# A change to a kernel

A Trainium2 kernel in raw Bass. Each change is traced through the code before it is run; then its result is given, and at the end why.

## The inputs

From the reference program:

~~~python
D_MODEL = 1024
BATCH = 1
SEQ = 512
DEPTH = 2
PLE_DIM = 256
HEAD_DIM = 64
N_Q_HEADS = 16
N_KV_HEADS = 4
Q_PER_KV = N_Q_HEADS // N_KV_HEADS
WINDOW = 128
BLOCK = 128
ROPE_THETA = 10000.0
ATT_Q = N_Q_HEADS * HEAD_DIM
ATT_KV = N_KV_HEADS * HEAD_DIM
RW_HEADS = 16
RW_HEAD = 64
RW_DIM = RW_HEADS * RW_HEAD
DECAY_RANK = 64
ICLR_RANK = 64
GATE_RANK = 160
RW_SHIFT_COLS = 3 * RW_DIM + DECAY_RANK + ICLR_RANK + GATE_RANK
D_IN = ATT_Q + 2 * ATT_KV + RW_SHIFT_COLS + 2 * D_MODEL
FFN_DIM = 2816
CONV_W = 3
NORM_EPS = 1e-6
GN_EPS = 64e-5
GRID_W = 64
CTX_LEN = 256
N_MIXERS = 3
Q_BLOCK = 128
ROPE_BASE = 10000.0
DIFF_DH = 64
DIFF_HEADS = D_MODEL // (2 * DIFF_DH)
GQA_DH = 128
GQA_HEADS = D_MODEL // GQA_DH
GQA_KV_HEADS = max(GQA_HEADS // 4, 1)
GQA_GROUP = GQA_HEADS // GQA_KV_HEADS
GLA_HEADS = 4
GLA_DK = D_MODEL // 2
GLA_DV = D_MODEL
GLA_DK_H = GLA_DK // GLA_HEADS
GLA_DV_H = GLA_DV // GLA_HEADS
GLA_GATE_RANK = 16
GLA_TAU = 16.0
GLA_CHUNK = 64
def setup_inputs(seed=0):
    out = dict(first_inputs(seed))
    for name, value in second_inputs(seed + 1).items():
        if name != "x":
            out[name + "_2"] = value
    return out
def setup_inputs(seed=0):
    import zlib
    import numpy as np
    out = dict(_drawn_inputs(seed))
    spreads = {}
    factors = {'att_sinks': 4.557,
     'rw_gn_b': 5.147,
     'conv_b': 4.876,
     'ctx_2': 3.694,
     'ada_b_2': 8.0,
     'norm1_g_2': 8.0,
     'norm2_g_2': 8.0,
     'diff_q_norm_2': 8.0,
     'diff_k_norm_2': 8.0,
     'diff_lambda_q1_2': 64.0,
     'diff_lambda_k1_2': 64.0,
     'diff_lambda_q2_2': 8.0,
     'diff_lambda_k2_2': 8.0,
     'diff_subln_2': 8.0,
     'gqa_q_norm_2': 8.0,
     'gqa_k_norm_2': 8.0}
    for name, (base, spread) in spreads.items():
        noise = np.random.default_rng([zlib.crc32(name.encode()), seed]).standard_normal(out[name].shape)
        drawn = base * np.exp(spread * noise) if base else spread * noise
        out[name] = jnp.asarray(drawn.astype(out[name].dtype))
    for name, factor in factors.items():
        out[name] = (out[name] * factor).astype(out[name].dtype)
    return out
~~~

## The kernel

This version passes the check below. Parts that the changes do not touch are left out, as marked.

~~~python
import itertools
import numpy as np
import concourse.bass as bass
import concourse.mybir as mybir
F32 = mybir.dt.float32
F32R = mybir.dt.float32r
I32 = mybir.dt.int32
ALU = mybir.AluOpType
ACT = mybir.ActivationFunctionType
AX_X = mybir.AxisListType.X
P = 128
D = 1024
DT = D // P
S = 512
# ... lines 15 to 29 left out
PIECE = 8
# ... lines 31 to 38 left out
SEG1 = [(0, S)]
SEG2 = [(0, S), (S, CTX)]
BIG = 44160
A1, TMP, TF = 10240, 30720, 25600
# ... lines 43 to 59 left out
CONST = {}
# ... lines 61 to 65 left out
    CONST[_n] = _at
    _at += _w
NCONST = _at
# ... lines 69 to 88 left out
    def take(self, k):
        base = self.n
        self.n += k
        return base
# ... lines 93 to 105 left out
        self.squares, self.sqm, self.spread = prog.s_sq.take(DT), prog.s_sqm.take(DT), prog.s_rsq.take(1)
        self.var, self.root = prog.s_var.take(1), prog.s_root.take(1)
class Prog:
    def __init__(self, nc, a):
        self.nc, self.a = nc, a
        self.T, self.V, self.A, self.G = nc.tensor, nc.vector, nc.scalar, nc.gpsimd
        self.views = {}
        self.ring = nc.alloc_sbuf_tensor("ring", [P, TURN, P], F32)
        self.hi = [nc.alloc_sbuf_tensor(f"whi{i}", [P, PIECE * P], F32R) for i in range(2)]
        self.lo = [nc.alloc_sbuf_tensor(f"wlo{i}", [P, PIECE * P], F32R) for i in range(2)]
        self.con = nc.alloc_sbuf_tensor("con", [P, NCONST], F32)
        self.tab = nc.alloc_sbuf_tensor("tab", [P, 2, S], F32)
# ... lines 118 to 133 left out
        self.s_st_x, self.s_ld_x, self.s_st_m, self.s_ld_m = sem("st_x"), sem("ld_x"), sem("st_m"), sem("ld_m")
        self.s_st_h, self.s_ld_h, self.s_out = sem("st_h"), sem("ld_h"), sem("st_out")
# ... lines 136 to 154 left out
    def view(self, name, at, *shape, dt=F32):
        n = int(np.prod(shape))
        assert at + n <= BIG, (name, at, shape)
        if name in self.views:
            assert self.views[name][1:] == (at, shape), name
        else:
            t = self.nc.alloc_sbuf_tensor_at(name, [P, *shape], dt, offset=self.big_at + 4 * at)
            self.views[name] = (t, at, shape)
        return self.views[name][0]
    def c(self, name, w=128):
        return self.con[:, CONST[name]:CONST[name] + w]
    def p1(self, name, j=0, w=1):
        return self.par[:, COLS1[name] + j:COLS1[name] + j + w]
# ... lines 168 to 170 left out
    def vdone(self):
        self.V.wait_ge(self.s_vq.h, self.s_vq.n)
    def vq(self, i):
        i.then_inc(self.s_vq.h, 1)
        self.s_vq.n += 1
# ... lines 176 to 180 left out
    def fence(self, T_waits=True):
        end = self.s_fence.take(4) + 4
        self.T.drain().then_inc(self.s_fence.h, 1)
        self.V.drain().then_inc(self.s_fence.h, 1)
        self.A.drain().then_inc(self.s_fence.h, 1)
        self.G.drain().then_inc(self.s_fence.h, 1)
# ... lines 187 to 217 left out
    def act_cuts(self, last):
        while self.act_cut <= last:
            k = self.act_cut
            p = self.piece_of[k]
            slot = p % SLOTS
            self.A.wait_ge(self.s_full[slot].h, 16 * (p // SLOTS + 1))
            if k >= 2:
                self.A.wait_ge(self.s_mm.h, self.cut_end[k - 2])
            raw = self.ring[:, slot * PIECE:(slot + 1) * PIECE, :].rearrange("p a b -> p (a b)")
            self.A.copy(self.hi[k % 2][:], raw).then_inc(self.s_cut_hi.h, 1)
            self.act_cut += 1
    def dve_cuts(self, last):
        while self.dve_cut <= last:
            k = self.dve_cut
            slot = self.piece_of[k] % SLOTS
            raw = self.ring[:, slot * PIECE:(slot + 1) * PIECE, :].rearrange("p a b -> p (a b)")
            self.V.wait_ge(self.s_cut_hi.h, k + 1)
            self.V.tensor_tensor(self.lo[k % 2][:], raw, self.hi[k % 2][:].bitcast(F32),
                                 ALU.subtract).then_inc(self.s_cut_lo.h, 1)
            self.dve_cut += 1
# ... lines 238 to 257 left out
    def column(self, steps, xh, xl, segs, banks, ready=None):
        for q in range(len(steps)):
            if ready:
                ready(q)
            self.column_step(steps, q, xh, xl, segs, banks)
    def column_step(self, steps, q, xh, xl, segs, banks):
        T, ps = self.T, self.ps
        last = q == len(steps) - 1
        hi, lo = self.halves_of(steps[q])
        for (c0, cw), b in zip(segs, banks):
            T.matmul(ps[:, b, 0:cw], hi, xh(q, c0, cw), start=q == 0, stop=False, skip_group_check=True)
            T.matmul(ps[:, b, 0:cw], hi, xl(q, c0, cw), start=False, stop=False, skip_group_check=True)
        for (c0, cw), b in zip(segs, banks):
            m = T.matmul(ps[:, b, 0:cw], lo, xh(q, c0, cw), start=False, stop=last, skip_group_check=True)
        m.then_inc(self.s_mm.h, 1)
    def two_columns(self, cols, xh, xl, segs, banks_of, ready):
        for c, q in PAIR:
            if c == 0:
                ready(q)
# ... lines 277 to 290 left out
    def stat_sum(self, st, j):
        T, w = self.T, st.w
        T.wait_ge(self.s_sq.h, st.squares + j + 1)
        for g in range(4):
            m = T.matmul(self.ps[32 * g:32 * g + 32, st.bank, 0:w], self.c("ones_d", 32),
                         st.sq[j % 2][:, g * w:(g + 1) * w], start=j == 0, stop=j == DT - 1, skip_group_check=True)
        m.then_inc(self.s_sqm.h, 1)
    def stat_spread(self, st, banks):
        T, w = self.T, st.w
        T.wait_ge(self.s_root.h, st.root + 1)
        for g in range(4):
            one = CONST["ident"] + 32 * g
            pick = self.con[:, one:one + 1].to_broadcast([P, P])
            ends = sorted({g * w, (g + 1) * w, *([S] if g * w < S < (g + 1) * w else [])})
            for c0, c1 in zip(ends, ends[1:]):
# ... lines 306 to 312 stand in the diff
        def pe():
            for j in sums:
                self.stat_sum(st, j)
            self.stat_spread(st, banks)
            yield
        def act():
            for j in squares:
                if ready:
# ... lines 321 to 326 stand in the diff
                    i = A.copy(hi[:, j, 0:wd], dst[:, j, 0:wd])
                else:
                    for si, (c0, cw) in enumerate(segs):
                        i = A.activation(hi[:, j, c0:c0 + cw], dst[:, j, c0:c0 + cw], ACT.Identity, bias=shift(j, si))
                i.then_inc(self.s_nhi.h, 1)
            yield
        def lower(j):
            V.wait_ge(self.s_nhi.h, b_hi + j + 1)
            if shift is None:
                i = V.tensor_tensor(lo[:, j, 0:wd], dst[:, j, 0:wd], hi[:, j, 0:wd].bitcast(F32), ALU.subtract)
            else:
                for si, (c0, cw) in enumerate(segs):
                    i = V.scalar_tensor_tensor(lo[:, j, c0:c0 + cw], dst[:, j, c0:c0 + cw], shift(j, si),
                                               hi[:, j, c0:c0 + cw].bitcast(F32), ALU.add, ALU.subtract)
# ... lines 341 to 346 stand in the diff
                    i = V.scalar_tensor_tensor(dst[:, j, c0:c0 + cw], self.X[:, j, c0:c0 + cw], gain(j, si),
                                               ps[:, banks[si], 0:cw], ALU.mult, ALU.mult)
                i.then_inc(self.s_normed.h, 1)
                if j >= 1:
                    lower(j - 1)
            lower(DT - 1)
            yield
        go(pe(), act(), dve())
        return b_lo
    def add_normed(self, Z, gain, st, sums, pe_first=None, pe_last=None, act_last=None, dve_pair=None):
        V, G, ps = self.V, self.G, self.ps
        b_zn, b_add, b_adv = self.s_zn.take(DT), self.s_xadd.take(DT // 2), self.s_xadv.take(DT // 2)
        def pe():
            for j in sums:
                self.stat_sum(st, j)
# ... lines 362 to 372 left out
        def dve():
            self.stat_inverse(st)
            V.wait_ge(self.s_rsq.h, st.spread + 1)
            for j in range(0, DT, 2):
                for i in (j + 1, j):
                    V.scalar_tensor_tensor(Z[:, i, :], Z[:, i, :], gain(i), ps[:, st.bank, :], ALU.mult,
                                           ALU.mult).then_inc(self.s_zn.h, 1)
                V.wait_ge(self.s_zn.h, b_zn + j + 2)
                V.tensor_tensor(self.X[:, j, 0:S], self.X[:, j, 0:S], Z[:, j, :], ALU.add).then_inc(self.s_xadv.h, 1)
# ... lines 382 to 384 left out
        def pool():
            for j in range(1, DT, 2):
                G.wait_ge(self.s_zn.h, b_zn + j)
                G.tensor_tensor(self.X[:, j, 0:S], self.X[:, j, 0:S], Z[:, j, :], ALU.add).then_inc(self.s_xadd.h, 1)
# ... lines 389 to 396 left out
    def halves(self, n, raw, hi, lo, ready=None):
        b_hi, b_lo = self.s_hhi.take(n), self.s_hlo.take(n)
        def act():
            for j in range(n):
                if ready:
                    ready(j)
                self.A.copy(hi(j), raw(j)).then_inc(self.s_hhi.h, 1)
            yield
        def dve():
            for j in range(n):
                self.V.wait_ge(self.s_hhi.h, b_hi + j + 1)
                self.V.tensor_tensor(lo(j), raw(j), hi(j).bitcast(F32), ALU.subtract).then_inc(self.s_hlo.h, 1)
# ... lines 409 to 411 left out
    def dense(self, cols, xh, xl, segs, banks_of, free, ready=None, pe_tick=None, act_tick=None,
# ... lines 413 to 424 left out
        def act():
            self.act_cuts(min(first + 1, self.ahead(first)))
            for n, steps in enumerate(cols):
                for st in steps:
                    if st.at + st.n == PIECE:
                        self.act_cuts(self.ahead(st.cut) if hold is None else min(hold, self.ahead(st.cut)))
# ... lines 431 to 433 left out
        def dve():
            self.dve_cuts(min(first + 1, self.ahead(first)))
            for n, steps in enumerate(cols):
                for st in steps:
                    if st.at + st.n == PIECE:
                        self.dve_cuts(self.ahead(st.cut) if hold is None else min(hold, self.ahead(st.cut)))
# ... lines 440 to 442 left out
        def pool():
            for n, steps in enumerate(cols):
# ... lines 445 to 448 left out
    def columns(self, n_out, kt, paired=False):
        steps = self.plan(n_out * kt)
        cols = [steps[n * kt:(n + 1) * kt] for n in range(n_out)]
        if paired:
            assert kt == PIECE and steps[0].at == 0
            base = steps[0].value
            for i, (c, q) in enumerate(PAIR):
# ... lines 456 to 459 left out
    def hybrid_sems(self):
# ... lines 461 to 474 left out
        self.s_knn, self.s_bonv = sem("kk_normed"), sem("bonus")
        self.s_pc = sem("chunk_decay")
        self.s_sp, self.s_sx, self.s_sa, self.s_sv, self.s_sg2 = ([sem(f"scan_{e}{g}") for g in range(2)]
                                                       for e in ("pe", "px", "act", "dve", "pool"))
        self.s_ymean, self.s_ysub, self.s_ysq, self.s_ysum = sem("y_mean"), sem("y_sub"), sem("y_sq"), sem("y_sum")
        self.s_rv1, self.s_rv2, self.s_rv = sem("rv_var"), sem("rv_root"), sem("rv")
        self.s_yspr, self.s_ynorm, self.s_yaff = sem("y_spread"), sem("y_normed"), sem("y_affine")
        self.s_ld_g2, self.s_g2mm, self.s_ld_w2, self.s_w2mm = sem("ld_g2"), sem("g2_mm"), sem("ld_w2"), sem("w2_mm")
        self.s_kdone = sem("k_scaled")
        self.s_ybon, self.s_ygate = sem("y_bonus"), sem("y_gated")
        self.s_z, self.s_u, self.s_conv, self.s_gelu = sem("z_copied"), sem("u_copied"), sem("conv"), sem("gelu")
        self.s_glu, self.s_pgate, self.s_ple = sem("glu"), sem("ple_gate"), sem("ple")
        self.s_emb = sem("embedded")
    def hybrid(self, layer, added):
        T, V, A, G = self.T, self.V, self.A, self.G
# ... lines 490 to 499 stand in the diff
        h = self.view("h", 6144, DT, S)
# ... lines 501 to 508 stand in the diff
            A.dma_start(self.par[:, 0:NC1], self.a["par1"][layer]).then_inc(self.s_par.h, 16)
            self.s_par.take(16)
        A.dma_start(self.h_spill.ap(), h[:]).then_inc(self.s_st_h.h, 16)
        self.s_st_h.take(16)
        A.dma_start(self.x_spill.ap(), self.X[:, :, 0:S]).then_inc(self.s_st_x.h, 16)
        self.s_st_x.take(16)
        A.dma_start(self.X[:, :, S:S + P], self.a["w2a2"][layer]).then_inc(self.s_ld_w2.h, 16)
        self.s_ld_w2.take(16)
        hh = lambda q, c0, cw: h_hi[:, q, c0:c0 + cw]
        hl = lambda q, c0, cw: h_lo[:, q, c0:c0 + cw]
        made = self.query_key_value(hh, hl, h_hi, h_lo, b_lo)
        T.wait_ge(self.s_par.h, self.s_par.n)
        V.wait_ge(self.s_par.h, self.s_par.n)
        A.wait_ge(self.s_par.h, self.s_par.n)
        G.wait_ge(self.s_par.h, self.s_par.n)
# ... lines 524 to 526 left out
        if layer == L - 1:
            self.load_tables("tab64")
        A.dma_start(self.m_spill.ap(), self.view("m", A1 + 12288, DT, S)[:]).then_inc(self.s_st_m.h, 16)
# ... lines 530 to 532 left out
        b_lo = self.recurrence_out(layer)
        return self.layer_embedding(layer, *self.conv_ffn(layer, b_lo))
    def query_key_value(self, hh, hl, h_hi, h_lo, b_lo):
        T, V, A, G, ps = self.T, self.V, self.A, self.G, self.ps
        q_, kk = self.view("q", A1, DT, S), self.view("k", A1 + 8192, 2, S)
        vt = self.view("vt", A1 + 9216, 4, 256)
        raw, t1, t2 = ([self.view(f"{n}{i}", A1 + 14336 + (2 * x + i) * S, S) for i in range(2)]
                       for x, n in enumerate(("q_raw", "q_t1", "q_t2")))
        cos, sin = self.tab[:, 0, :], self.tab[:, 1, :]
# ... lines 542 to 548 left out
        kdup, b_kd = self.view("k_dup", A1 + 10240, 4, S), self.s_kd.take(8)
        dst = lambda n: q_[:, n, :] if n < DT else kk[:, n - DT, :]
# ... lines 551 to 568 left out
        def turn(n):
# ... lines 570 to 573 left out
            V.tensor_tensor(dst(n), t1[n % 2][:], t2[n % 2][:], ALU.add).then_inc(self.s_roped.h, 1)
# ... lines 575 to 582 left out
        def ready(q):
            T.wait_ge(self.s_nlo.h, b_lo + q + 1)
        go(*self.dense(cols, hh, hl, SEG1, lambda n: [n % 4], free, ready, pe_tick, act_tick, dve_tick, pool_tick, True))
        def pe():
            rot(n_out - 1)
            T.wait_ge(self.s_raw_c.h, b_raw + n_out)
            for q, st in enumerate(rows):
                hi, lo = self.halves_of(st)
# ... lines 591 to 621 left out
    def window_attention(self, hh, hl, roped, k_doubled, v_copied):
        T, V, A, G, ps, sml = self.T, self.V, self.A, self.G, self.ps, self.sml
# ... lines 624 to 691 left out
        def pe_gate(i):
            j, part = divmod(i, 2)
            if part == 0 and j >= 1:
                T.wait_ge(self.s_gate.h, b_gate + j)
            for q in range(4 * part, 4 * part + 4):
                st = cols[j][q]
                hi, lo = self.halves_of(st)
# ... lines 699 to 715 left out
        def act_gate(i):
            j, part = divmod(i, 2)
# ... lines 718 to 721 left out
        def dve_gate(i):
            j, part = divmod(i, 2)
            if part:
                self.dve_cuts(self.ahead(cols[j][-1].cut))
        def dve_low(g):
            V.wait_ge(self.s_hhi.h, b_ohi + g + 1)
            V.tensor_tensor(o_lo[:, 2 * g:2 * g + 2, :], o_[:, 2 * g:2 * g + 2, :],
                            o_hi[:, 2 * g:2 * g + 2, :].bitcast(F32), ALU.subtract).then_inc(self.s_hlo.h, 1)
        def act():
            A.wait_ge(self.s_st_h.h, self.s_st_h.n)
            self.act_cuts(min(cols[0][0].cut + 1, self.ahead(cols[0][0].cut)))
            for it in range(N + 3):
                if it < N:
                    i, lo = it % 2, 256 - width(steps[it][0])
# ... lines 736 to 763 left out
        def dve():
            self.dve_cuts(min(cols[0][0].cut + 1, self.ahead(cols[0][0].cut)))
            for it in range(N + 3):
                if it < N:
                    n, g = steps[it]
                    i, kw, lo = it % 2, width(n), 256 - width(n)
# ... lines 770 to 775 left out
                    V.tensor_tensor(Sb[i][:, 2:4, lo:256], heads(bank(it, 1))[:, :, lo:256], band,
                                    ALU.add).then_inc(self.s_msk.h, 1)
# ... lines 778 to 786 left out
                    V.tensor_tensor(es, sink, mx, ALU.subtract).then_inc(self.s_es.h, 1)
# ... lines 788 to 804 left out
        def pool():
            for it in range(N):
                kw, lo = width(steps[it][0]), 256 - width(steps[it][0])
# ... lines 808 to 821 left out
    def recurrence_operands(self, hh, hl):
        T, V, A, G, ps, sml = self.T, self.V, self.A, self.G, self.ps, self.sml
# ... lines 824 to 840 left out
        part = [(None, n) for n in range(3)] + [(1, j) for j in range(DT)] + [(0, 0)]
# ... lines 842 to 857 left out
        def pe_low(j):
            T.wait_ge(self.s_low.h, b_low + 1)
            if j == 0:
                T.wait_ge(self.s_ld_w2.h, self.s_ld_w2.n)
# ... lines 862 to 909 left out
        def act_tick(n, value):
# ... lines 911 to 923 left out
            if 3 <= n < 3 + DT:
                j = n - 3
                A.wait_ge(self.s_w2mm.h, b_wm + j + 1)
                A.activation(AT[:, j, :], ps[:, 3, :], ACT.Sigmoid, bias=self.p1("w0", j)).then_inc(self.s_sg.h, 1)
                A.activation(BB[:, j, :], ps[:, 4, :], ACT.Sigmoid, bias=self.p1("a0", j)).then_inc(self.s_ia.h, 1)
            if 4 <= n < 4 + DT:
# ... lines 930 to 933 left out
                A.activation(sq[j % 2][:], K[:, j, :], ACT.Square, scale=self.p1("k_k", j)).then_inc(self.s_ksq.h, 1)
# ... lines 935 to 939 left out
        def dve_first(j):
# ... lines 941 to 947 left out
            V.tensor_scalar(kf[i][:], BB[:, j, :], self.p1("k_a", j), ka1[:, j:j + 1], ALU.mult,
                            ALU.add).then_inc(self.s_kf.h, 1)
# ... lines 950 to 965 left out
        def dve_tick(n, value):
            if n < N:
                V.wait_ge(self.s_dd.h, b_dd + n + 1)
                p, j = part[n]
                dst = low[:, j, :] if p is None else ops[:, DT * p + j, :]
                mu = self.p1("mu_low", j) if p is None else self.p1("mu_rkv", DT * p + j)
                V.scalar_tensor_tensor(dst, dd[n % 2][:], mu, zb[n % 2][:, 1:S + 1], ALU.mult,
                                       ALU.add).then_inc(self.s_shift.h, 1)
            if 4 <= n < 4 + DT:
                j = n - 4
                V.wait_ge(self.s_sg.h, b_sg + j + 1)
                V.tensor_tensor_scan(AT[:, j, :], self.con[:, CONST["segs"]:CONST["segs"] + S], AT[:, j, :], 0.0,
                                     ALU.mult, ALU.add).then_inc(self.s_lc.h, 1)
# ... lines 979 to 989 left out
        def pool_tick(n, value):
            if n == 0:
                G.wait_ge(self.s_ones.h, ones_at + 1)
            if n < N:
# ... lines 994 to 996 left out
                G.tensor_tensor(dd[n % 2][:], zb[n % 2][:, 0:S], zb[n % 2][:, 1:S + 1],
                                ALU.subtract).then_inc(self.s_dd.h, 1)
# ... lines 999 to 1033 left out
        def ready(g):
# ... lines 1035 to 1070 left out
    def act_ahead(self):
        A = self.A
        A.dma_start(self.view("h_again", TMP + 6144, DT, S)[:], self.h_spill.ap()).then_inc(self.s_ld_h.h, 16)
# ... lines 1074 to 1107 left out
    def scan_products(self, g, m, ops):
# ... lines 1109 to 1111 left out
        def product(way, bank, at, wide, *terms, begin=True, signal=None):
            for j in range(GP):
                for u in range(2):
                    src, dst = rows(way[0], u), rows(way[1], u)
# ... lines 1116 to 1122 left out
        def mat(name, part=None):
# ... lines 1124 to 1129 left out
    def scan_own(self, g, m, ops, base, ready):
# ... lines 1131 to 1134 left out
        X, Pw, Y = mat("zz", 0), mat("zz", 1), mat("zz", 2)
# ... lines 1136 to 1249 left out
        A, ps = self.A, self.ps
# ... lines 1251 to 1300 left out
    def scan_dve(self, g, m, base):
        V, ps = self.V, self.ps
# ... lines 1303 to 1317 left out
        def with_rr(c, name):
            own(c, name)
            V.tensor_tensor(m["aa"][:, mine, :], one(1), m["rr"][:, mine, :], ALU.add).then_inc(sv, 1)
        for c in range(NCH + 1):
# ... lines 1322 to 1333 left out
            if new:
                own(c, "p2")
                V.wait_ge(self.s_sg2[g].h, base[3] + SCAN_POOL.after(c, "pw"))
                V.tensor_tensor(Pw, one(2), Pw, ALU.add).then_inc(sv, 1)
# ... lines 1338 to 1340 left out
            if new:
                own(c, "p3")
                V.tensor_tensor(Pw, one(2), Pw, ALU.add).then_inc(sv, 1)
# ... lines 1344 to 1346 left out
            if new:
                own(c, "p4")
                V.tensor_tensor(Pw, one(2), Pw, ALU.add).then_inc(sv, 1)
# ... lines 1350 to 1353 left out
            if old:
                across(c, "st")
                own(c, "ya")
                V.tensor_tensor(m["st"][:, mine, :], one(0), m["st"][:, mine, :], ALU.add).then_inc(sv, 1)
                V.wait_ge(sv, base[2] + SCAN_DVE.after(c, "st"))
                at = 32 + (c - 1) * DT + GP * g
                V.tensor_tensor(m["st"][:, mine, :], m["st"][:, mine, :],
                                self.sml[:, at:at + GP].unsqueeze(2).to_broadcast([P, GP, CH]),
                                ALU.mult).then_inc(sv, 1)
# ... lines 1363 to 1366 left out
    def scan_pool(self, g, m, base):
        G = self.G
        mine = slice(GP * g, GP * g + GP)
        eye = self.c("eye64", CH).unsqueeze(1).to_broadcast([P, GP, CH])
        for c in range(NCH + 1):
            yield
            yield
            if c < NCH:
                G.wait_ge(self.s_sa[g].h, base[1] + SCAN_ACT.after(c, "tx"))
                G.tensor_tensor(m["zz"][:, mine, 1, :], m["zz"][:, mine, 0, :], eye,
                                ALU.add).then_inc(self.s_sg2[g].h, 1)
            for _ in range(PLACES - 2):
                yield
    def recurrence_out(self, layer):
        T, V, A, G, ps = self.T, self.V, self.A, self.G, self.ps
# ... lines 1382 to 1389 left out
        h_hi = self.view("h2_hi", A1 + 8192, DT, S, dt=F32R)
        h_lo = self.view("h2_lo", TMP + 6144, DT, S, dt=F32R)
# ... lines 1392 to 1396 left out
        A.dma_start(g2[:], self.a["g2"][layer]).then_inc(self.s_ld_g2.h, 16)
        A.dma_start(MA[:], self.m_spill.ap()).then_inc(self.s_ld_m.h, 16)
# ... lines 1399 to 1409 left out
        sums = {0: (0, 1, 2), 1: (3, 4, 5), 2: (6, 7)}
# ... lines 1411 to 1435 left out
        def pe_gate():
            for j in range(3):
                pe_mean(j)
            for n, steps in enumerate(cols):
                if n > 0:
                    T.wait_ge(self.s_gate.h, b_gate + n)
                self.column(steps, lambda q, c0, cw: h_hi[:, q, c0:c0 + cw], lambda q, c0, cw: h_lo[:, q, c0:c0 + cw],
                            SEG1, [7], (lambda q: T.wait_ge(self.s_hlo.h, b_hlo + q + 1)) if n == 0 else None)
# ... lines 1444 to 1455 left out
        def act_gate(n, value):
# ... lines 1457 to 1466 left out
            if n == DT - 1:
                A.wait_ge(self.s_ybon.h, b_bon + DT)
                A.dma_start(self.X[:, :, 0:S], self.x_spill.ap()).then_inc(self.s_ld_x.h, 16)
                if layer == L - 1:
                    A.dma_start(self.X[:, :, S:T2], self.a["ctx"]).then_inc(self.s_late.h, 16)
        def dve_sub(j):
            V.wait_ge(self.s_ymean.h, b_mean + j + 1)
            V.tensor_tensor(Y[:, j, :], Y[:, j, :], ps[:, j % 6, :], ALU.subtract).then_inc(self.s_ysub.h, 1)
        def dve_norm(j):
# ... lines 1476 to 1478 left out
            V.tensor_scalar(Y[:, j, :], Y[:, j, :], self.p1("gn_w", j), self.p1("gn_b", j), ALU.mult,
                            ALU.add).then_inc(self.s_yaff.h, 1)
# ... lines 1481 to 1484 left out
        def dve_gate(n, value):
            for j in outs.get(n - 1, ()):
                V.wait_ge(self.s_hhi.h, b_hhi + DT + j + 1)
                V.tensor_tensor(y_lo[:, j, :], Y[:, j, :], y_hi[:, j, :].bitcast(F32),
                                ALU.subtract).then_inc(self.s_hlo.h, 1)
            for j in means.get(n, ()):
                dve_sub(j)
            if n == 2:
                V.wait_ge(self.s_ysum.h, b_sum + DT)
                V.tensor_scalar(rv, ps[0:2 * DT, 6, :], 1.0 / HD, GN_EPS, ALU.mult, ALU.add).then_inc(self.s_rv1.h, 1)
# ... lines 1495 to 1500 left out
        def pool_gate(n, value):
            for j in outs.get(n, ()):
                G.wait_ge(self.s_yaff.h, b_aff + j + 1)
                G.tensor_tensor(Y[:, j, :], Y[:, j, :], BON[:, j, 0:S], ALU.add).then_inc(self.s_ybon.h, 1)
        def act_first():
            A.wait_ge(self.s_ld_h.h, self.s_ld_h.n)
            for j in range(DT):
                A.copy(h_hi[:, j, :], H[:, j, :]).then_inc(self.s_hhi.h, 1)
# ... lines 1509 to 1511 left out
        def dve_first():
            V.wait_ge(self.s_ld_h.h, self.s_ld_h.n)
            for j in range(DT):
                V.wait_ge(self.s_hhi.h, b_hhi + j + 1)
                V.tensor_tensor(h_lo[:, j, :], H[:, j, :], h_hi[:, j, :].bitcast(F32),
                                ALU.subtract).then_inc(self.s_hlo.h, 1)
# ... lines 1518 to 1539 left out
        def dve_low(j):
            V.wait_ge(self.s_hhi.h, b_hhi + 2 * DT + j + 1)
            V.tensor_tensor(m_lo[:, j, :], GB[:, j, :], m_hi[:, j, :].bitcast(F32),
                            ALU.subtract).then_inc(self.s_hlo.h, 1)
        def dve_y(n, value):
            if n == 0:
                V.wait_ge(self.s_ld_m.h, self.s_ld_m.n)
# ... lines 1547 to 1552 left out
            V.tensor_tensor(GB[:, n, :], GB[:, n, :], MA[:, n, :], ALU.add).then_inc(self.s_mix.h, 1)
# ... lines 1554 to 1558 left out
        st = Stats(self, TMP + 8192, S, 7)
        def free_z(n):
            if n >= 4:
                T.wait_ge(self.s_z.h, b_z + n - 3)
                T.wait_ge(self.s_sq.h, st.squares + n - 3)
# ... lines 1564 to 1576 left out
    def first_norms(self, Z, b_z, st):
        V, A, G = self.V, self.A, self.G
        V.wait_ge(self.s_z.h, b_z + DT)
        G.wait_ge(self.s_ld_x.h, self.s_ld_x.n)
        V.wait_ge(self.s_ld_x.h, self.s_ld_x.n)
        b_add = self.add_normed(Z, lambda j: self.p1("post", j), st, [DT - 1])
        h_hi = self.view("h3_hi", A1 + 19488, DT, S, dt=F32R)
        h_lo = self.view("h3_lo", 6144, DT, S, dt=F32R)
# ... lines 1585 to 1588 left out
        T, V, A, ps = self.T, self.V, self.A, self.ps
# ... lines 1590 to 1619 left out
    def conv_ffn(self, layer, b_lo):
        T, V, A, G, ps = self.T, self.V, self.A, self.G, self.ps
        h_hi = self.view("h3_hi", A1 + 19488, DT, S, dt=F32R)
        h_lo = self.view("h3_lo", 6144, DT, S, dt=F32R)
# ... lines 1624 to 1637 left out
        A.dma_start(PE_[:], self.a["p"][layer]).then_inc(self.s_ple_in.h, 16)
# ... lines 1639 to 1646 left out
        def lower(j):
            V.wait_ge(self.s_hhi.h, b_hhi + j + 1)
            V.tensor_tensor(a_lo[:, j, :], AC[:, j, :], a_hi(j).bitcast(F32), ALU.subtract).then_inc(self.s_hlo.h, 1)
# ... lines 1650 to 1673 left out
        def dve_tick(n, value):
# ... lines 1675 to 1685 left out
            V.scalar_tensor_tensor(cv[i][:], ub[i][:, 0:S], self.p1("cw", at), cv[i][:], ALU.mult,
                                   ALU.add).then_inc(self.s_conv.h, 1)
# ... lines 1688 to 1698 left out
        go(*self.dense(cols, lambda q, c0, cw: h_hi[:, q, c0:c0 + cw], lambda q, c0, cw: h_lo[:, q, c0:c0 + cw], SEG1,
                       lambda n: [n % 4], free, lambda q: T.wait_ge(self.s_nlo.h, b_lo + q + 1), pe_tick, act_tick,
# ... lines 1701 to 1715 left out
        for j in range(2):
            V.wait_ge(self.s_hhi.h, b_ph + j + 1)
            V.tensor_tensor(p_lo[:, j, :], PE_[:, j, :], p_hi[:, j, :].bitcast(F32), ALU.subtract).then_inc(self.s_hlo.h, 1)
        cols = self.columns(DT, FT)
        b_z = self.s_z.take(DT)
        st = Stats(self, TF, S, 7)
        def free(n):
            if n >= 4:
                T.wait_ge(self.s_z.h, b_z + n - 3)
                T.wait_ge(self.s_sq.h, st.squares + n - 3)
# ... lines 1726 to 1746 left out
    def layer_embedding(self, layer, st_z, b_z, b_ph):
        T, V, A, ps = self.T, self.V, self.A, self.ps
# ... lines 1749 to 1758 left out
        def pe_embed(n):
            if n < 4:
                T.wait_ge(self.s_z.h, b_z + n + 5)
                T.wait_ge(self.s_sq.h, st_z.squares + n + 5)
            else:
                T.wait_ge(self.s_emb.h, b_e + n - 3)
            self.column(cols_e[n], lambda q, c0, cw: p_hi[:, q, c0:c0 + cw], lambda q, c0, cw: p_lo[:, q, c0:c0 + cw],
                        SEG1, [n % 4], (lambda q: T.wait_ge(self.s_hlo.h, b_ph + q + 1)) if n == 0 else None)
# ... lines 1767 to 1775 left out
        def act_last(added):
# ... lines 1777 to 1779 left out
            for j in range(DT):
                self.x_added(A, added, j)
                A.copy(x_hi[:, j, :], self.X[:, j, 0:S]).then_inc(self.s_hhi.h, 1)
# ... lines 1783 to 1786 left out
        def lower(j):
            V.wait_ge(self.s_hhi.h, b_hhi + j + 1)
            V.tensor_tensor(x_lo[:, j, :], self.X[:, j, 0:S], x_hi[:, j, :].bitcast(F32),
                            ALU.subtract).then_inc(self.s_hlo.h, 1)
# ... lines 1791 to 1801 left out
        st = Stats(self, 43072, S, 7)
# ... lines 1803 to 1860 left out
        V = self.V
        V.wait_ge(self.s_par.h, self.s_par.n)
        for layer in range(2):
# ... lines 1864 to 1883 left out
        T, V, A, ps, sml = self.T, self.V, self.A, self.ps, self.sml
# ... lines 1885 to 1994 left out
    def diff_attention(self):
        T, V, A, G, ps, sml, lam = self.T, self.V, self.A, self.G, self.ps, self.sml, self.lam
# ... lines 1997 to 2007 left out
        before = [sum(len(r) for r in rounds[:s]) for s in range(N + 1)]
# ... lines 2009 to 2095 left out
        def dve():
            for t in range(N + 2):
# ... lines 2098 to 2106 left out
                if t >= 2:
                    s = t - 2
                    V.wait_ge(self.s_awgt.h, b_wgt + s + 1)
                    V.scalar_tensor_tensor(e(s, 0), e(s, 0), stat[s % 4][0][:, 2:3], e(s, 1), ALU.mult,
                                           ALU.add).then_inc(self.s_acomb.h, 1)
# ... lines 2112 to 2128 left out
    def add_gated(self, layer, which, kt, segs, xh, xl, ready, st):
        T, V, A, ps = self.T, self.V, self.A, self.ps
# ... lines 2131 to 2142 left out
        def leave(n):
            A.wait_ge(self.s_gx.h, b_gx + n + 1)
            A.dma_start(self.a["out"][:, n, :], self.X[:, n, 0:S]).then_inc(self.s_out.h, 16)
# ... lines 2146 to 2166 left out
    def swiglu(self, layer, segs, b_lo, st):
        T, V, A, ps = self.T, self.V, self.A, self.ps
# ... lines 2169 to 2187 left out
        def lower(j):
            V.wait_ge(self.s_hhi.h, b_hhi + j + 1)
            V.tensor_tensor(a_lo[:, j, 0:wd], AC[:, j, 0:wd], a_hi(j)[:, 0:wd].bitcast(F32),
                            ALU.subtract).then_inc(self.s_hlo.h, 1)
# ... lines 2192 to 2218 left out
        go(*self.dense(cols, self.h2h, self.h2l, segs, banks_of, free, lambda q: T.wait_ge(self.s_nlo.h, b_lo + q + 1),
# ... lines 2220 to 2228 left out
    def load_tables(self, name):
        self.A.dma_start(self.tab[:], self.a[name]).then_inc(self.s_load.h, 16)
# ... lines 2231 to 2234 left out
    def project(self, q_segs, n_k, gains, rot, sel, width, ready, scale, v_width, v_rows, first, lam=False):
        T, V, A, G, ps, con = self.T, self.V, self.A, self.G, self.ps, self.con
        n_q = DT
        N = n_q + n_k
        segs = lambda n: q_segs if n < n_q else SEG2
        tile = lambda n: self.Q2[:, n, :] if n < n_q else self.K2[:, n - n_q, :]
        gain = lambda n: gains[0] if n < n_q else gains[1]
# ... lines 2242 to 2340 left out
        def var(x):
            V.wait_ge(self.s_hsum.h, b_sum + (N if x else n_q))
            V.tensor_scalar(rows[x], ps[0:32 * groups[x], 6 + x, 0:256], 1.0 / width, EPS, ALU.mult,
                            ALU.add).then_inc(self.s_hvar.h, 1)
# ... lines 2345 to 2347 left out
        def rope(n):
# ... lines 2349 to 2351 left out
            V.tensor_tensor(t2[n % 2][:], ps[:, rot_bank(n), :], self.tab[:, 1, :], ALU.mult).then_inc(self.s_hsin.h, 1)
            V.wait_ge(self.s_hcos.h, b_cos + n + 1)
            V.wait_ge(self.s_hsin.h, b_sin + n + 1)
            V.tensor_tensor(tile(n)[:, 0:S], t1[n % 2][:], t2[n % 2][:], ALU.add).then_inc(self.s_hrope.h, 1)
        def query_scales():
# ... lines 2357 to 2359 left out
            dst = self.rq[:, 0:32 * n].rearrange("p (g b k) -> p b g k", b=2, k=16)
# ... lines 2361 to 2382 left out
        def pool_tick(n, value):
# ... lines 2384 to 2386 left out
            G.tensor_tensor(t1[n % 2][:], tile(n)[:, 0:S], self.tab[:, 0, :], ALU.mult).then_inc(self.s_hcos.h, 1)
# ... lines 2388 to 2390 left out
        def pe():
# ... lines 2392 to 2397 left out
            for s, st in enumerate(steps):
                r, q = divmod(s, DT)
                hi, lo = self.halves_of(st)
# ... lines 2401 to 2461 left out
    def diff_layer(self, added):
        T = self.T
        self.x_added(self.V, added, DT - 1)
        b_lo = self.mod_norm(0, 0, SEG2, self.mod_stats(SEG2), ready=lambda j: self.x_added(self.A, added, j))
        self.wait_tables()
        self.project(SEG2, DT, (self.p2("dq"), self.p2("dk")), self.c("rot_ax64"), "sel", 64,
                     lambda q: T.wait_ge(self.s_nlo.h, b_lo + q + 1), DIFF_HD ** -0.5, 4, 2, 2, lam=True)
        self.load_tables("tab128")
        self.diff_attention()
        st = self.mod_stats(SEG2)
        self.project_normed(0, st)
        b_lo = self.mod_norm(0, 1, SEG2, st, squares=[DT - 1], sums=[DT - 2, DT - 1])
        st = self.mod_stats(SEG2)
        self.swiglu(0, SEG2, b_lo, st)
        return st
    def gqa_layer(self, st):
        T, G = self.T, self.G
        Q2, K2, VTM, O2 = self.Q2, self.K2, self.VTM, self.O2
        b_lo = self.mod_norm(1, 0, SEG2, st, squares=[DT - 1], sums=[DT - 2, DT - 1])
        self.wait_tables()
        self.project(SEG1, 2, (self.p2("gq"), self.p2("gk")), self.c("rot_ax128"), "sel_all", 128,
                     lambda q: T.wait_ge(self.s_nlo.h, b_lo + q + 1), 128 ** -0.5, 2, 1, 4)
# ... lines 2484 to 2492 left out
        st = self.mod_stats(SEG1)
        self.project_out(1, SEG1, st)
        b_lo = self.mod_norm(1, 1, SEG1, st, squares=[DT - 1], sums=[DT - 2, DT - 1])
        self.swiglu(1, SEG1, b_lo, None)
    def project_normed(self, layer, st):
        T, V, A, ps, con = self.T, self.V, self.A, self.ps, self.con
# ... lines 2499 to 2506 left out
        def pe_sum(h):
            at = CONST["sel_all"] + 14 - 2 * h
            T.wait_ge(self.s_hsq.h, b_sq + h + 1)
            for g in range(3):
                m = T.matmul(ps[32 * g:32 * g + 32, 6, 0:256], con[:, at:at + 32], sq[h % 2][:, 256 * g:256 * g + 256],
                             start=h == 0, stop=h == DT - 1, skip_group_check=True)
            m.then_inc(self.s_hsum.h, 1)
        def pe_spread(h):
# ... lines 2515 to 2518 left out
            for g in range(3):
                one = CONST["ident"] + 32 * g + 2 * h
                m = T.matmul(ps[:, 2 + 2 * (h % 3) + g // 2, 256 * (g % 2):256 * (g % 2) + 256],
                             con[0:96, one:one + 1].to_broadcast([96, P]), rows, start=True, stop=True,
                             skip_group_check=True)
            m.then_inc(self.s_hspr.h, 1)
        def ready(q):
# ... lines 2526 to 2539 left out
        def lower(h):
            V.wait_ge(self.s_hhi.h, b_hhi + h + 1)
            V.tensor_tensor(o_lo[:, h, :], O2[:, h, :], o_hi[:, h, :].bitcast(F32), ALU.subtract).then_inc(self.s_hlo.h, 1)
        def dve():
            V.wait_ge(self.s_hsum.h, b_sum + DT)
            V.tensor_scalar(rows, ps[0:96, 6, 0:256], 1.0 / P, EPS, ALU.mult, ALU.add).then_inc(self.s_hvar.h, 1)
            V.wait_ge(self.s_hroot.h, b_root + 1)
            V.reciprocal(rows, rows).then_inc(self.s_hrows.h, 1)
            for h in range(DT):
                V.wait_ge(self.s_hspr.h, b_spr + h + 1)
                for si, (c0, cw) in enumerate(SEG2):
                    i = V.scalar_tensor_tensor(O2[:, h, c0:c0 + cw], O2[:, h, c0:c0 + cw], self.lam[:, 6:7],
                                               ps[:, 2 + 2 * (h % 3) + si, 0:cw], ALU.mult, ALU.mult)
                i.then_inc(self.s_scaled.h, 1)
                if h >= 1:
                    lower(h - 1)
            lower(DT - 1)
            yield
        self.stat_table()
        for h in range(DT):
            pe_sum(h)
        for h in range(3):
            pe_spread(h)
        go(act(), dve())
        self.add_gated(layer, 0, DT, SEG2, lambda q, c0, cw: o_hi[:, q, c0:c0 + cw],
                       lambda q, c0, cw: o_lo[:, q, c0:c0 + cw], ready, st)
    def start(self):
        V, con, tab, sync = self.V, self.con, self.tab, self.nc.sync
        self.X = self.view("x", 0, DT, T2)
# ... lines 2569 to 2606 stand in the diff
        A.activation(self.tab[:, 1, :], self.rest[0], ACT.Sin)
        A.activation(self.tab[:, 0, :], self.rest[1], ACT.Sin).then_inc(self.s_sin.h, 1)
        A.wait_ge(self.s_late.h, 16)
        A.activation(self.cond[:], self.cond[:], ACT.Silu).then_inc(self.s_cond.h, 1)
        self.s_cond.take(1)
    def whole(self):
        V, A = self.V, self.A
        self.hybrid_sems()
        self.second_sems()
        self.start()
        self.second_views()
        added = None
        for layer in range(L):
            added = self.hybrid(layer, added)
        V.wait_ge(self.s_late.h, 32)
# ... lines 2622 to 2625 left out
def key_segments(s0, s1):
    out = []
    for c0, cw, b in ((0, S, 0), (S, CTX, 1)):
        lo, hi = max(s0, c0), min(s1, c0 + cw)
        if lo < hi:
            out.append((lo, hi - lo, b))
    return out
def _tiles(w):
    kk, nn = w.shape
    return w.reshape(kk // P, P, nn // P, P).transpose(2, 0, 1, 3).reshape(-1, P, P)
def _rows(w, width):
    kk, nn = w.shape
    return (w.reshape(kk // P, P, nn // (width * P), width, P).transpose(2, 0, 3, 1, 4).reshape(-1, P, P))
def _blocks(w):
    kk, nn = w.shape
    return (w.reshape(kk // P, P, nn // (16 * P), 4, 4, P).transpose(2, 0, 3, 4, 1, 5).reshape(-1, P, P))
# ... lines 2642 to 2648 left out
def _constants():
    con = np.zeros((P, NCONST), np.float32)
    def put(name, m):
        con[:, CONST[name]:CONST[name] + m.shape[1]] = m
# ... lines 2653 to 2698 left out
    put("invf", np.tile(inv, 4)[:, None])
    return con
def _axial(dh):
# ... lines 2702 to 2706 left out
    ang = np.concatenate([r, r, c, c], axis=-1).astype(np.float32)
# ... lines 2708 to 2807 left out
~~~

## The check

Each version is built for the chip and then run in the instruction-level simulator with its race detector on. The run must end, and the outputs must be finite and agree with the reference within bounds. A version can fail by a data race, a semaphore race, a deadlock, NaN or inf, wrong values, a read of memory that it has not written, or a refusal by the build. The simulator fills memory that was never written with NaN and refuses most reads of bytes that still belong to an earlier tile.

## Change 1, to the kernel above

~~~diff
--- before.py
+++ after.py
@@ -306,7 +306,8 @@
                 m = T.matmul(self.ps[:, banks[c0 // S], c0 % S:c0 % S + c1 - c0], pick,
                              self.inv[:, c0 - g * w:c1 - g * w], start=True, stop=True, skip_group_check=True)
         m.then_inc(self.s_rsq.h, 1)
-    def norm_to(self, dst, segs, gain, banks, st, hi, lo, shift=None, ready=None, squares=range(DT), sums=range(DT)):
+    def norm_to(self, dst, segs, gain, banks, st, hi, lo, shift=None, ready=None, squares=range(DT), sums=range(DT),
+                first_cuts=False):
         A, V, ps = self.A, self.V, self.ps
         wd = sum(c for _, c in segs)
         b_norm, b_hi, b_lo = self.s_normed.take(DT), self.s_nhi.take(DT), self.s_nlo.take(DT)
@@ -321,6 +322,8 @@
                     ready(j)
                 self.stat_square(st, j, self.X[:, j, 0:wd])
             self.stat_root(st)
+            if first_cuts:
+                self.act_cuts(1)
             for j in range(DT):
                 A.wait_ge(self.s_normed.h, b_norm + j + 1)
                 if shift is None:
@@ -341,6 +344,8 @@
             i.then_inc(self.s_nlo.h, 1)
         def dve():
             self.stat_inverse(st)
+            if first_cuts:
+                self.dve_cuts(1)
             V.wait_ge(self.s_rsq.h, st.spread + 1)
             for j in range(DT):
                 for si, (c0, cw) in enumerate(segs):
@@ -490,10 +495,9 @@
         if layer == 0:
             A.dma_start(self.par[:, 0:NC1], self.a["par1"][0]).then_inc(self.s_par.h, 16)
             V.wait_ge(self.s_par.h, self.s_par.take(16) + 16)
-            A.wait_ge(self.s_ld_x.h, self.s_ld_x.n)
             V.wait_ge(self.s_ld_x.h, self.s_ld_x.n)
             self.stat_table()
-            ready, gain = None, "pre"
+            ready, gain = (lambda j: A.wait_ge(self.s_ld_x.h, 16 * (j // 2 + 1))), "pre"
         else:
             self.x_added(V, added, DT - 1)
             ready, gain = (lambda j: self.x_added(A, added, j)), "pre_next"
@@ -501,8 +505,11 @@
         h_hi = self.view("h_hi", TMP, DT, S, dt=F32R)
         h_lo = self.view("h_lo", TMP + 4096, DT, S, dt=F32R)
         st = Stats(self, TMP, S, 6)
-        b_lo = self.norm_to(h, SEG1, lambda j, si: self.p1(gain, j), [6], st, h_hi, h_lo, ready=ready)
+        b_lo = self.norm_to(h, SEG1, lambda j, si: self.p1(gain, j), [6], st, h_hi, h_lo, ready=ready,
+                            first_cuts=layer == 0)
         if layer == 0:
+            self.rest.append(self.turned_back(1))
+            V.drain().then_inc(self.s_rest.h, 1)
             self.tables()
         A.wait_ge(self.s_normed.h, self.s_normed.n)
         if layer > 0:
@@ -2569,38 +2576,42 @@
         self.s_sin, self.s_late, self.s_rest = Sem(self.nc, "sines"), Sem(self.nc, "load_late"), Sem(self.nc, "angles")
         sync.dma_start(con[:], self.a["con"]).then_inc(self.s_load.h, 16)
         sync.dma_start(tab[:].bitcast(I32)[:, 0, :], self.a["pos"]).then_inc(self.s_load.h, 16)
-        sync.dma_start(self.X[:, :, 0:S], self.a["x"]).then_inc(self.s_ld_x.h, 16)
+        for j in range(0, DT, 2):
+            sync.dma_start(self.X[:, j:j + 2, 0:S], self.a["x"][:, j:j + 2, :]).then_inc(self.s_ld_x.h, 16)
         self.s_load.take(32)
-        self.s_ld_x.take(16)
+        self.s_ld_x.take(8 * DT)
         self.T.wait_ge(self.s_load.h, 32)
         V.wait_ge(self.s_load.h, 32)
         self.A.wait_ge(self.s_load.h, 32)
         self.G.wait_ge(self.s_load.h, 32)
-        ang, nn, *rest = (self.view(n, A1 + i * S, S)[:] for i, n in enumerate(("ang", "turns", "rest0", "rest1")))
+        ang = self.view("ang", A1, S)[:]
+        self.vq(V.tensor_copy(ang, tab[:].bitcast(I32)[:, 0, :]))
+        self.vdone()
+        self.vq(V.tensor_scalar(ang, ang, con[:, CONST["invf"]:CONST["invf"] + 1], None, ALU.mult))
+        self.rest = [self.turned_back(0)]
+    def turned_back(self, i):
+        V = self.V
+        ang, nn, r_ = (self.view(n, A1 + k * S, S)[:] for n, k in (("ang", 0), ("turns", 1), (f"rest{i}", 2 + i)))
         two_pi, c1, magic = 6.283185307179586, 6.28125, 12582912.0
         c2 = float(np.array(int(np.float32(two_pi - c1).view(np.int32)) >> 12 << 12, np.int32).view(np.float32))
         c3 = two_pi - c1 - c2
-        self.vq(V.tensor_copy(ang, tab[:].bitcast(I32)[:, 0, :]))
+        shift = 0.25 * i
         self.vdone()
-        self.vq(V.tensor_scalar(ang, ang, con[:, CONST["invf"]:CONST["invf"] + 1], None, ALU.mult))
-        for r_, shift in zip(rest, (0.0, 0.25)):
-            self.vdone()
-            self.vq(V.tensor_scalar(nn, ang, 1.0 / two_pi, shift, ALU.mult, ALU.add))
-            self.vdone()
-            self.vq(V.tensor_scalar(nn, nn, magic, magic, ALU.add, ALU.subtract))
-            self.vdone()
-            self.vq(V.scalar_tensor_tensor(r_, nn, -c1, ang, ALU.mult, ALU.add))
-            self.vdone()
-            self.vq(V.scalar_tensor_tensor(r_, nn, -c2, r_, ALU.mult, ALU.add))
-            self.vdone()
-            self.vq(V.scalar_tensor_tensor(r_, nn, -c3, r_, ALU.mult, ALU.add))
-            self.vdone()
-            self.vq(V.tensor_scalar(r_, r_, shift * two_pi, None, ALU.add))
-            self.vdone()
-            self.vq(V.tensor_scalar(r_, r_, 3.14159, -3.14159, ALU.min, ALU.max))
-            self.vdone()
-        self.rest = rest
-        V.drain().then_inc(self.s_rest.h, 1)
+        self.vq(V.tensor_scalar(nn, ang, 1.0 / two_pi, shift, ALU.mult, ALU.add))
+        self.vdone()
+        self.vq(V.tensor_scalar(nn, nn, magic, magic, ALU.add, ALU.subtract))
+        self.vdone()
+        self.vq(V.scalar_tensor_tensor(r_, nn, -c1, ang, ALU.mult, ALU.add))
+        self.vdone()
+        self.vq(V.scalar_tensor_tensor(r_, nn, -c2, r_, ALU.mult, ALU.add))
+        self.vdone()
+        self.vq(V.scalar_tensor_tensor(r_, nn, -c3, r_, ALU.mult, ALU.add))
+        self.vdone()
+        self.vq(V.tensor_scalar(r_, r_, shift * two_pi, None, ALU.add))
+        self.vdone()
+        self.vq(V.tensor_scalar(r_, r_, 3.14159, -3.14159, ALU.min, ALU.max))
+        self.vdone()
+        return r_
     def tables(self):
         A = self.A
         A.wait_ge(self.s_rest.h, 1)
~~~

### Trace

1. The diff in order.
 - `norm_to` gains `first_cuts=False`.
 - Its `act()` runs `self.act_cuts(1)` after `stat_root`, touching `ring`, `hi[0..1]`, `s_full`, `s_cut_hi`.
 - Its `dve()` runs `self.dve_cuts(1)` after `stat_inverse`, touching `lo[0..1]`, `s_cut_lo`.
 - `hybrid`, layer 0: the ScalarE wait for all of x is removed, and `ready(j)` waits `s_ld_x >= 16 * (j // 2 + 1)`.
 - `hybrid`, after the norm: `turned_back(1)`, a VectorE drain on `s_rest`, then `tables()`.
 - `start`: one x load becomes four of two tiles each on `sync`, all on `s_ld_x`, with `take(8 * DT)`. The angle work is split, and of the two `turned_back` calls only `turned_back(0)` stays there.

2. Count of the loads. `for j in range(0, DT, 2)` with DT = 8 gives j = 0, 2, 4, 6, so four DMAs of +16 each, 64 in all. `take(8 * DT)` takes 64. VectorE's `V.wait_ge(self.s_ld_x.h, self.s_ld_x.n)` waits for 64, the sum of all four, so it is met only by every increment. That wait is sound.
 Slices: `X[:, j:j + 2, 0:S]` and `a["x"][:, j:j + 2, :]` are both [128, 2, 512], and cover tiles 0 to 7 once.

3. ScalarE's waits. In `act()`, `ready(j)` precedes `self.stat_square(st, j, self.X[:, j, 0:wd])`. By hand: j = 0 and 1 wait for 16; j = 2 and 3 for 32; j = 4 and 5 for 48; j = 6 and 7 for 64. The question is whether 16 can mean anything other than the first DMA having landed.
 The four `sync.dma_start` calls stand in a loop with no wait between them, so all four are in flight on one semaphore.
 The Trainium skill's DMA page says that a DMA's 16 is the sum of up to sixteen separate engine completions, and that completion is not FIFO per issuing engine. It also says that two in-flight DMAs sharing a semaphore can let a wait for 16·(k+1) pass before DMA k has landed.
 Trip j = 0: suppose engines 0 to 14 have finished the first load (15) and engine 0 has finished the second (1). The sum is 16, while engine 15's partitions of tiles 0 and 1 are missing. `A.wait_ge(self.s_ld_x.h, 16)` passes and the square reads bytes still to be written.
 Trips at 32 and 48 have the same form. Only trip 64 is safe.

4. Does something else order ScalarE behind the whole load? The removed line `A.wait_ge(self.s_ld_x.h, self.s_ld_x.n)` did that. In `start`, ScalarE waits only `s_load >= 32`, which counts `con` and `pos`. Those loads carry a different semaphore, and their arrival says nothing about x.
 The VectorE wait for 64 comes before `stat_table()`, whose body is left out, so an ordering through it cannot be shown. Printed VectorE work before the squares signals ScalarE only through `s_rest`, which `tables()` waits on after the norm.
 So the three lower waits can be met by different sets of increments, with nothing printed to repair them.

5. Contrast inside the kernel. The ring loads wait `self.s_full[slot].h` at `16 * (p // SLOTS + 1)`, one semaphore per slot. `s_load` is waited at 32, the total of its two first loads. Neither has the pattern of step 3. The new x loads are one stream on one semaphore with intermediate waits.

6. The early cuts. `act_cuts(1)` runs k = 0 and 1. Both skip the `cut_end` wait, because `k >= 2` is false, and wait for their slot's load. They write `hi[0]` and `hi[1]`, which have no earlier reader in layer 0. `dve_cuts(1)` waits `s_cut_hi` at 1 and 2, both raised by ScalarE before its norm copies.
 Afterwards `act_cut` and `dve_cut` are 2, and `dense` calling `act_cuts(min(first + 1, ...))` finds nothing to do if first is 0.
 Whether `piece_of[0]` and `piece_of[1]` exist before the first `columns` call lies in lines left out; no finding rests on it.

7. Could the early cuts deadlock? VectorE stops for `s_cut_hi` after `stat_inverse`; ScalarE raises it after `stat_root`. TensorE's `stat_spread` waits `s_root`, which comes before the cuts on ScalarE. ScalarE's wait on `s_normed` follows its cuts, so VectorE's cuts do not wait on anything behind VectorE's own norm. No cycle appears in the printed lines; the issue of the ring loads is left out.

8. The angles. `turned_back(1)` uses `ang` at A1, `turns` at A1 + 512 and `rest1` at A1 + 1536, that is 10240 to 12288 in words. Between the two calls the norm writes `h` at 6144 to 10240, and `h_hi`, `h_lo` from TMP = 30720. There is no overlap, so `ang` survives.
 The names and places match `view`'s assertion: `ang` at k = 0, `turns` at 1, `rest0` at 2, `rest1` at 3.
 The opening `vdone()` waits for the last `vq`, so reuse of `turns` is ordered. Shift is 0.0 for i = 0 and 0.25 for i = 1, as formerly.

9. Readers of the angles. `A.activation(self.tab[:, 1, :], self.rest[0], ACT.Sin)` and the `self.rest[1]` one follow `A.wait_ge(self.s_rest.h, 1)`, raised by the drain after `turned_back(1)`. `tables()` is called after `self.rest.append(...)`, so both list entries exist at that time.
 The overwrite of `tab[:, 0, :]` comes after VectorE's copy of the positions, ordered through the same drain. This part closes.

10. Weighing. The angle move and the cuts hold as far as they are printed. The shared `s_ld_x` with waits at 16, 32 and 48 while four DMAs are in flight is a wait that increments of different DMAs can meet, present whatever the data. Its consequence is an unordered read of X by ScalarE, so a data race is the nearest alternative label; the semaphore itself is met first. The remaining doubt is whether the detector treats loads of one queue as finishing in order. The forecast is a semaphore race at ScalarE's first partial wait on `s_ld_x`.

Verdict before the run: it fails with a semaphore race (chance of passing: 15 in 100).

### Result

The version failed with a semaphore race.

~~~text
SemaphoreRace: Activation (I-143) waits for semaphore $113 ld_x >= 16, which can be met by SP (I-52) (incremented it to 16) and also by SP (I-55) (incremented it to 64): on hardware the wait may pass after either.
~~~

## Trying a fix

Step 3 found this fault: Activation I-143 is its j = 0 wait for `ld_x >= 16`; SP I-52 reaches 16 and SP I-55 reaches 64, the first and last of four loads. Each load gets its own semaphore; four idle load semaphores serve.

~~~diff
--- before.py
+++ after.py
@@ -496,7 +496,8 @@
             A.dma_start(self.par[:, 0:NC1], self.a["par1"][0]).then_inc(self.s_par.h, 16)
             V.wait_ge(self.s_par.h, self.s_par.take(16) + 16)
-            V.wait_ge(self.s_ld_x.h, self.s_ld_x.n)
+            for s in self.s_x_in:
+                V.wait_ge(s.h, 16)
             self.stat_table()
-            ready, gain = (lambda j: A.wait_ge(self.s_ld_x.h, 16 * (j // 2 + 1))), "pre"
+            ready, gain = (lambda j: A.wait_ge(self.s_x_in[j // 2].h, 16)), "pre"
         else:
             self.x_added(V, added, DT - 1)
@@ -2577,8 +2578,9 @@
         sync.dma_start(con[:], self.a["con"]).then_inc(self.s_load.h, 16)
         sync.dma_start(tab[:].bitcast(I32)[:, 0, :], self.a["pos"]).then_inc(self.s_load.h, 16)
+        self.s_x_in = [self.s_ld_x, self.s_ld_h, self.s_ld_m, self.s_ld_w2]
         for j in range(0, DT, 2):
-            sync.dma_start(self.X[:, j:j + 2, 0:S], self.a["x"][:, j:j + 2, :]).then_inc(self.s_ld_x.h, 16)
+            sync.dma_start(self.X[:, j:j + 2, 0:S], self.a["x"][:, j:j + 2, :]).then_inc(self.s_x_in[j // 2].h, 16)
+            self.s_x_in[j // 2].take(16)
         self.s_load.take(32)
-        self.s_ld_x.take(8 * DT)
         self.T.wait_ge(self.s_load.h, 32)
         V.wait_ge(self.s_load.h, 32)
~~~

During the first norm each of the four semaphores has one load of 16, so only that load meets its wait. ScalarE issues the later loads on them after its own four waits. The printed later waits use the running count, which `take(16)` raises with each load. No semaphore is added. The risks are a left-out wait that uses an absolute count, and a hidden fault in the early cuts or angles; both look small. Chance of passing: 84 in 100.

The patched version passed the check.

The run confirms that the race on `ld_x` is gone and that the borrowed counts pass. The patched version was not run on a chip. The patch cures the fault and gives up no part of the change: the four loads, the waits by pairs, the early cuts and the split angle work stay. No other printed place shows the slip.

## Why change 1 failed

The deciding rule is the message's, and the Trainium skill's DMA page agrees: of two DMAs in flight on one semaphore, the later one's partial completions can let a wait for the earlier one pass. Before the change, a single x load made up the whole count, so `A.wait_ge(self.s_ld_x.h, self.s_ld_x.n)` had one source. A chip would be harmed too (not run): `stat_square` could read partitions of tiles 0 and 1 that have not landed.

The trace in hindsight. Step 3 decided it, and its counts hold: four loads, a total of 64, and only the wait at 64 needs them all. The result settles the doubt in step 10: the detector does not take loads of one queue as finishing in order. Steps 4, 6 and 7 partly rested on left-out lines: the body of `stat_table`, the creation of `piece_of`, and the issue of the ring loads. Step 7 also places the raising of `s_root` on ScalarE, but the bodies of `stat_root` and `stat_inverse` are left out, and `stat_spread` reads `self.inv` behind that wait, so VectorE's `stat_inverse` may raise it; both calls come before the cuts on their engines, so the step's conclusion does not depend on which. The patched version keeps the early cuts and the split angle work, which agrees with steps 6 to 9.

To carry over. When one DMA is split into several on one semaphore and a consumer begins to wait for partial counts, check that each later piece's increments are ordered after the wait or after the increments that it counts. If they are ordered after neither, the partial count does not show which piece has landed; wait for the full total or give each piece its own semaphore.
